# A change to a kernel

A Trainium2 kernel in Tile for eight cores. Each change is traced through the code before it is run; then its result is given, and at the end why.

## The inputs

From the reference program:

~~~python
D_MODEL = 1024
BATCH = 1
SEQ = 256
DEPTH = 2
CHUNK = 64
D_MIX = D_MODEL
D_POOL = D_MIX // 2
POOL_WINDOWS = (2, 4, 8, 16)
N_POOL_GROUPS = len(POOL_WINDOWS)
POOL_GROUP = D_POOL // N_POOL_GROUPS
D_MLSTM = D_MIX - D_POOL
N_MLSTM_HEADS = 4
MLSTM_HEAD_DIM = D_MLSTM // N_MLSTM_HEADS
CONV_WIDTH = 4
D_IN = D_POOL + 4 * D_MLSTM + 2 * N_MLSTM_HEADS
D_FF_DENSE = ((8 * D_MODEL // 3 + 127) // 128) * 128
N_EXPERTS = 8
TOP_K = 2
D_FF_EXPERT = 7 * D_MODEL // 2
N_DENSE_LAYERS = (DEPTH + 1) // 2
N_MOE_LAYERS = DEPTH // 2
ALPHA = (2 * DEPTH) ** 0.25
BETA = (8 * DEPTH) ** -0.25
LN_EPS = 1e-5
kernel_name = "hybrid_pool_mlstm_moe_deepnorm"
~~~

## The kernel

This version passes the check below. Parts that the changes do not touch are left out, as marked.

~~~python
from concourse import mybir
import concourse.bass as bass
AF = mybir.ActivationFunctionType
ALU = mybir.AluOpType
AX = mybir.AxisListType
bf = mybir.dt.bfloat16
f32 = mybir.dt.float32
i32 = mybir.dt.int32
M8 = ("core_a", "core_b", "hbm")
ALPHA = 4.0 ** 0.25
EPS = 1e-5
LNEXP = "natural_log_exp_and_others"
GROUPS = [list(range(8))]
# ... lines 14 to 23 left out
def kernel(tc, ins, outs):
    nc = tc.nc
    out = outs[0]
    V, S, G, T, SP = nc.vector, nc.scalar, nc.gpsimd, nc.tensor, nc.sync
    pid = nc.partition_id()
    hh = pid // 2
    pp = pid % 2
    NOSYNC = mybir.DependencyInfo(mybir.DependencyClass.NoSync, mybir.DependencyReason.DATA)
    SYNC = mybir.DependencyInfo(mybir.DependencyClass.Sync, mybir.DependencyReason.DATA)
    import contextlib
    es = contextlib.ExitStack()
    with es:
# ... lines 36 to 39 left out
        def ctile(shape, dt, name):
            return cp.tile(shape, dt, name=name)
        def act4(shape, dt, name):
            return ap_.tile(shape, dt, name=name, tag="act4", bufs=5)
# ... lines 44 to 50 stand in the diff
            if len(queue) >= DEPTH:
                tc.add_manual_dep(i.ins, queue[-DEPTH].ins.name, SYNC, reason="throttle")
            queue.append(i)
            return i
        x = ins["x"]
        xtok = act4([128, 2, 1024], bf, "xtok")
# ... lines 57 to 64 stand in the diff
        def win(l, col):
            return ins["w_in"][l].rearrange("(k p) f -> p k f", p=128)[:, :, bass.ds(hh * 128 + col, 128)]
# ... lines 67 to 73 left out
        def load_wout(l):
            load(E2[:, 2 + l], ins["w_out"][l].rearrange("(k p) f -> p k f", p=128))
# ... lines 76 to 92 stand in the diff
        identb = ctile([128, 128], bf, "identb")
        V.tensor_copy(identb[:], ident[:])
        ones = ctile([128, 128], f32, "ones")
        V.memset(ones[:], 1.0)
        onesd = ctile([128, 128], bf, "onesd")
        V.memset(onesd[:], 1.0 / 1024)
        onesb = ctile([128, 128], bf, "onesb")
# ... lines 100 to 102 left out
        epsc = ctile([128, 1], f32, "epsc")
# ... lines 104 to 108 left out
        tri = ctile([128, 128], f32, "tri")
        V.tensor_scalar(tri[:], dif[:, 128:256], 0.0, None, ALU.is_ge)
# ... lines 111 to 116 stand in the diff
        V.tensor_scalar(maskp[:], xd[:], 0.0, -1e30, ALU.is_lt, ALU.mult)
        w4 = ctile([128, 4], f32, "w4")
# ... lines 119 to 130 left out
            V.tensor_tensor(out=bt[:, i], in0=bt[:, i], in1=rcn[:], op=ALU.mult)
        V.tensor_scalar(xd[:], xd[:], 0.0, None, ALU.is_equal)
# ... lines 133 to 141 stand in the diff
        par = ctile([128, 160], f32, "par")
        V.tensor_copy(par[:], psP[:])
# ... lines 144 to 148 left out
        diag = ctile([128, 2, 2, 4, 128], bf, "diag")
        for l in range(2):
            for qk in range(2):
                for j in range(4):
                    V.tensor_scalar(diag[:, l, qk, j], identb[:], cw(l, j, qk), None, ALU.mult)
        bgsel = ctile([128, 4], f32, "bgsel")
        V.tensor_copy(bgsel[:].rearrange("p (m o) -> p m o", o=1), bgraw[:].rearrange("p (m c) -> p m c", c=4)[:, :, bass.ds(hh, 1)])
        gsel = ctile([128, 2, 8, 2], bf, "gsel")
        for l in range(2):
            V.tensor_copy(gsel[:, l].rearrange("p k (t o) -> p k t o", o=1), gw[:, l].rearrange("p k (t c) -> p k t c", c=4)[:, :, :, bass.ds(hh, 1)])
        pcol = lambda i, l, k: par[:, i * 16 + l * 8 + k: i * 16 + l * 8 + k + 1]
        xT = act4([128, 8, 256], bf, "xT")
        for b in range(2):
            pt = bank([128, 8, 128], bf, "ptx")
            for k in range(8):
                T.transpose(pt[:, k], xtok[:, b, k * 128:(k + 1) * 128], identb[:])
            (V.tensor_copy if b == 0 else S.copy)(xT[:, :, b * 128:(b + 1) * 128], pt[:])
        def seq_mm(items):
# ... lines 167 to 195 stand in the diff
            for z in range(2):
# ... lines 197 to 213 stand in the diff
        V.tensor_copy(hgb[:].rearrange("p (m o) -> p m o", o=1), par[:, 0:64].rearrange("p (m c) -> p m c", c=8)[:, :, bass.ds(pid, 1)])
        def mixer(l, XT, E, ln):
            U = E2[:, l]
            gs = gsel[:, l]
            psG = bank([128, 2, 2], f32, "psG")
# ... lines 219 to 226 stand in the diff
                for k in range(8):
                    main["g"].append((psG[:, b], XT[:, k, tk(b)], gs[:, k], b == 0 and k == 0))
# ... lines 229 to 231 left out
            for b in range(2):
                for k in range(8):
                    main["v"].append((psV[:, b], XT[:, k, tk(b)], E[:, k, 256:384], b == 0 and k == 0))
            for b in range(2):
# ... lines 236 to 255 stand in the diff
                V.tensor_copy(sto[:], st[:, bass.ds(pp * 128, 128)])
                fin = lambda o, a, r: T.matmul(o, a, r, start=False, stop=True, skip_group_check=True)
                for b in range(2):
                    fin(psG[:, b], st[:, tk(b)], sc[:, 640:642])
                for z in range(2):
                    fin(psQ[:, z], sc[:, tk(z)], st[:])
                for b in range(2):
# ... lines 263 to 268 stand in the diff
                    V.tensor_tensor(out=gat[:, b], in0=psG[:, b], in1=bgsel[:, 2 * l:2 * l + 2], op=ALU.add)
# ... lines 270 to 277 stand in the diff
            psB = bank([128, 2], f32, "psB")
            T.matmul(psB[:, 0:1], tri[:], lf[:, 0:1], start=True, stop=False, skip_group_check=True)
# ... lines 280 to 285 left out
            psR = bank([128, 256], f32, "psR")
            for b in range(2):
# ... lines 288 to 317 stand in the diff
            S.activation(sg[:, 256:384], psC[:, 0, own], AF.Exp, scale=-1.0, bias=ncb[:, 2 * l:2 * l + 1])
            S.activation(sg[:], sg[:], AF.Ln, bias=1.0)
# ... lines 320 to 339 left out
            so = tmp([128, 128], f32, "so")
# ... lines 341 to 348 left out
            psN = bank([128, 129], f32, "psN")
            for i in range(2):
                T.matmul(psN[:], wt[:, i], va[:, i, 0:129], start=i == 0, stop=i == 1)
            bst = tmp([128, 6], f32, "bst")
            V.bn_stats(bst[:], psN[:, 0:128])
# ... lines 354 to 369 stand in the diff
            dT = tmp([128, 128], bf, "dT")
            S.copy(dT[:], psD[:])
# ... lines 372 to 379 left out
            with tc.collective(replica_groups=GROUPS, shared_outs=[yg[:]], sems=1) as cc:
                (rv,) = cc.sems
                cc.remote_dma_broadcast_einops(yg[:], ys[:], remote_sem=rv, repeat="R p j t -> S p R j t")
                cc.wait_inc(rv, 16, acquire=[yg[:]])
            pX = bank([128, 256], f32, "pX")
            n = 0
            for j in range(2):
                for h in range(4):
# ... lines 388 to 402 stand in the diff
        WD = wp.tile([128, 3, 1024], bf, name="WD", tag="s4")
        for z in range(4):
            load(WG[:, 2 * z:2 * z + 2], ins["wg_dense"][0].rearrange("(k p) f -> p k f", p=128)[:, 2 * z:2 * z + 2])
        for z in range(4):
            load(WU[:, 2 * z:2 * z + 2], ins["wu_dense"][0].rearrange("(k p) f -> p k f", p=128)[:, 2 * z:2 * z + 2])
# ... lines 408 to 426 stand in the diff
            p = bank([128, 2, 256], f32, "pg%d" % j)
            pg.append(p)
# ... lines 429 to 449 stand in the diff
                T.matmul(pf[d // 2][:, d % 2], WD[0:n, j, d * 128:(d + 1) * 128], at[0:n, j], start=j == 0 and d % 2 == 0, stop=j == 2 and d % 2 == 1, skip_group_check=True)
        fs = act4([128, 8, 256], bf, "fs")
# ... lines 452 to 454 left out
        with tc.collective(replica_groups=GROUPS, shared_outs=[fr[:]], sems=1) as cc:
            (rv,) = cc.sems
            cc.remote_dma_broadcast_einops(fr[:], fs[:], remote_sem=rv, rearrange="R p S t -> S p R t")
            cc.wait_inc(rv, 16, acquire=[fr[:]])
        pa = bank([128, 256], f32, "pa")
# ... lines 460 to 477 stand in the diff
        for j in range(7):
            a = wp.tile([128, 8, 512], bf, name="cg%d" % j, tag=slots[3 * j])
# ... lines 480 to 483 left out
            for t, nm in ((a, "wg_exp"), (u, "wu_exp")):
                for z in range(4):
# ... lines 486 to 528 stand in the diff
        RT = act4([128, 8, 148], f32, "RT")
        with tc.collective(replica_groups=GROUPS, shared_outs=[RT[:]], sems=1) as cc:
            (rv,) = cc.sems
            cc.remote_dma_broadcast_einops(RT[:], rt[:], remote_sem=rv, repeat="R p f -> S p R f")
            cc.wait_inc(rv, 16, acquire=[RT[:]])
        tot = tmp([128, 2, 10], f32, "tot")
# ... lines 535 to 538 left out
        V.tensor_tensor(out=vr[:], in0=mu[:], in1=mu[:], op=ALU.mult)
# ... lines 540 to 553 left out
        V.tensor_tensor(out=sel[:], in0=lo[:, :, 0], in1=mx[:, :, 1], op=ALU.is_ge)
# ... lines 555 to 564 left out
        cnts = tmp([1, 2], i32, "cnts")
# ... lines 566 to 569 left out
        PB = tmp([128, 2, 256], bf, "PB", "nm")
        hT_tok = act4([128, 2, 1024], bf, "hT_tok")
# ... lines 572 to 576 left out
        V.tensor_tensor(out=dl[:], in0=lo[:, :, 0], in1=mx[:, :, 0], op=ALU.subtract)
        S.activation(cwt[:], dl[:], AF.Exp)
        V.tensor_tensor(out=dl[:], in0=mx[:, :, 1], in1=mx[:, :, 0], op=ALU.subtract)
# ... lines 580 to 582 left out
        V.tensor_tensor(out=cwt[:], in0=cwt[:], in1=dl[:], op=ALU.mult)
        V.tensor_tensor(out=cwt[:], in0=cwt[:], in1=sel[:], op=ALU.mult)
        n_reg = T.value_load(cnts[0:1, 0:1], min_val=1, max_val=256)
        w_reg = T.value_load(cnts[0:1, 1:2], min_val=1, max_val=512)
# ... lines 587 to 595 stand in the diff
                    T.matmul(pgt[:, z], hT_tok[:, b, k * 128:(k + 1) * 128], PB[:, b], start=z == 0 and b == 0, stop=z == 1 and b == 1, skip_group_check=True)
            for z in range(2):
                k = k2 * 2 + z
                if z == 0:
                    V.tensor_scalar(heT[:, k], pgt[:, z], pcol(0, 1, k), pcol(1, 1, k), ALU.mult, ALU.add)
# ... lines 601 to 672 stand in the diff
                    S.activation(os_[:, b, dh * 512:(dh + 1) * 512], pv, AF.Copy, scale=cwt[:, b:b + 1])
        orv = act4([128, 2, 1024], bf, "orv")
        with tc.collective(replica_groups=GROUPS, shared_outs=[orv[:]], sems=1) as cc:
            (rv,) = cc.sems
            cc.remote_dma_broadcast_einops(orv[:], os_[:], remote_sem=rv, rearrange="R (S q) b f -> S (R q) b f")
            cc.wait_inc(rv, 16, acquire=[orv[:]])
        pfi = yps[0][0]
        for dq in range(4):
            for b in range(2):
                T.matmul(pfi[dq * 32:(dq + 1) * 32, 0:256], selB[:, b], orv[:, b, dq * 256:(dq + 1) * 256], start=b == 0, stop=b == 1, skip_group_check=True)
        rf = tmp([128, 256], f32, "rf", "mean")
        st = tmp([128, 2], f32, "stf")
        V.scalar_tensor_tensor(rf[:], pfi[:, 0:256], 1.0, hres[:], ALU.mult, ALU.add, accum_out=st[:, 0:1])
        rq = tmp([128, 256], f32, "rq", "rstd")
        S.activation(rq[:], rf[:], AF.Square, accum_out=st[:, 1:2])
        pst = yps[0][1]
        T.matmul(pst[:, 0:2], gm[:], st[:], start=True, stop=True)
        mvf = tmp([128, 2], f32, "mvf")
        V.tensor_copy(mvf[:], pst[:, 0:2])
        vf = tmp([128, 1], f32, "vf")
        V.tensor_tensor(out=vf[:], in0=mvf[:, 0:1], in1=mvf[:, 0:1], op=ALU.mult)
        V.tensor_tensor(out=vf[:], in0=mvf[:, 1:2], in1=vf[:], op=ALU.subtract)
# ... lines 695 to 704 stand in the diff
            cc.remote_dma_broadcast_einops(oe[:], of[:], remote_sem=rv, repeat="R p f -> S p R f")
            cc.wait_inc(rv, 16, acquire=[oe[:]])
        n = 0
        for dq in range(4):
# ... lines 709 to 712 left out
~~~

## The check

Each version is built for the chip and then run in the instruction-level simulator with its race detector on. The run must end, and the outputs must be finite and agree with the reference within bounds. A version can fail by a data race, a semaphore race, a deadlock, NaN or inf, wrong values, a read of memory that it has not written, or a refusal by the build. The simulator fills memory that was never written with NaN and refuses most reads of bytes that still belong to an earlier tile. Tile gives a tile its slot at its first write; tiles of one tag take their slots in the order in which the code first writes them, while other ready work may be reordered; a deadlock over slots is found when the kernel is built. The race detector takes semaphore waits and drains, with what follows from them, as order. Queue order serves between TensorE's matmuls and transposes, except in the row-tile case below; on another engine it does not order a compute instruction's write after an earlier compute instruction's read, whatever the distance. It also counts as data races, when nothing orders them, two engines on one PSUM bank and 32-partition quadrant, reads included; two matmuls from different row tiles of one tiling mode into one bank and quadrant; and two Pool instructions in which different Q7 cores both read or both write the same 16 partitions, the cores being counted from each operand's start partition. A wait on an engine's compute instruction covers its earlier compute instructions. Most reads of SBUF or PSUM bytes last written under another tensor's name are refused, padding included.

## Change 1, to the kernel above

~~~diff
--- before.py
+++ after.py
@@ -44,7 +44,7 @@
         def tmp(shape, dt, name, tag=None, bufs=1):
             return tp.tile(shape, dt, name=name, tag=tag or name, bufs=bufs)
         S.preload_act_table_set(LNEXP)
-        DEPTH = 4
+        DEPTH = 3
         queue = []
         def load(dst, src):
             i = SP.dma_start(out=dst, in_=src)
@@ -57,8 +57,9 @@
         for b in range(2):
             load(xtok[:, b], x[0, b * 128:(b + 1) * 128, :])
         gw = ctile([128, 2, 8, 8], bf, "gw")
-        for l in range(2):
+        def load_gw(l):
             load(gw[:, l], ins["w_in"][l].rearrange("(k p) f -> p k f", p=128)[:, :, 2560:2568])
+        load_gw(0)
         E0 = wp.tile([128, 8, 512], bf, name="E0", tag="s0")
         E1 = wp.tile([128, 8, 512], bf, name="E1", tag="s1")
         E2 = wp.tile([128, 4, 8, 128], bf, name="E2", tag="e2")
@@ -76,17 +77,17 @@
         load_wout(0)
         parA = ctile([128, 128], bf, "parA")
         parB = ctile([32, 128], bf, "parB")
-        G.dma_start(out=parA[64:128], in_=ins["conv_w"][:, :, :].rearrange("l j (c p) -> (l j c) p", p=128))
-        G.dma_start(out=parB[0:16], in_=ins["conv_b"][:, :].rearrange("l (c p) -> (l c) p", p=128))
+        S.dma_start(out=parA[64:128], in_=ins["conv_w"][:, :, :].rearrange("l j (c p) -> (l j c) p", p=128))
+        S.dma_start(out=parB[0:16], in_=ins["conv_b"][:, :].rearrange("l (c p) -> (l c) p", p=128))
         bgraw = ctile([128, 16], bf, "bgraw")
-        G.dma_start(out=bgraw[:], in_=ins["b_gates"][:, :].flatten().partition_broadcast(128))
+        S.dma_start(out=bgraw[:], in_=ins["b_gates"][:, :].flatten().partition_broadcast(128))
         for i, nm in enumerate(("ln1_g", "ln1_b", "ln2_g", "ln2_b")):
-            G.dma_start(out=parA[i * 16:(i + 1) * 16], in_=ins[nm][:, :].rearrange("l (c p) -> (l c) p", p=128))
-        G.dma_start(out=parB[16:24], in_=ins["pool_scale"][:, :].rearrange("l (c p) -> (l c) p", p=128))
-        G.dma_start(out=parB[24:32], in_=ins["mlstm_g"][:, :].rearrange("l (c p) -> (l c) p", p=128))
+            S.dma_start(out=parA[i * 16:(i + 1) * 16], in_=ins[nm][:, :].rearrange("l (c p) -> (l c) p", p=128))
+        S.dma_start(out=parB[16:24], in_=ins["pool_scale"][:, :].rearrange("l (c p) -> (l c) p", p=128))
+        S.dma_start(out=parB[24:32], in_=ins["mlstm_g"][:, :].rearrange("l (c p) -> (l c) p", p=128))
         pw = ctile([128, 2, 128], bf, "pw")
         for l in range(2):
-            G.dma_start(out=pw[:, l], in_=ins["pool_w"][l, bass.ds(hh, 1)].rearrange("o c d -> (o c) d"))
+            S.dma_start(out=pw[:, l], in_=ins["pool_w"][l, bass.ds(hh, 1)].rearrange("o c d -> (o c) d"))
         ident = ctile([128, 128], f32, "ident")
         V.memset(ident[:], 1.0)
         G.affine_select(out=ident[:], in_=ident[:], pattern=[[1, 128]], compare_op=ALU.is_equal, fill=0.0, base=0, channel_multiplier=-1)
@@ -111,6 +112,8 @@
         trisb = ctile([128, 128], bf, "trisb")
         V.tensor_scalar(trisb[:], dif[:, 128:256], 0.0, None, ALU.is_gt)
         xd = tmp([128, 2, 128], f32, "xd", "scr", 2)
+        zerob = ctile([128, 512], bf, "zerob")
+        V.memset(zerob[:], 0.0)
         for i in range(2):
             V.tensor_copy(xd[:, i], dif[:, bass.ds(pp * 128 + (1 - i) * 128, 128)])
         maskp = ctile([128, 2, 128], f32, "maskp")
@@ -133,9 +136,9 @@
         band = ctile([128, 2, 128], bf, "band")
         V.tensor_tensor(out=band[:], in0=bt[:], in1=xd[:], op=ALU.subtract)
         ps = es.enter_context(contextlib.ExitStack())
-        pA = ps.enter_context(tc.psum_pool(name="psA", bufs=8))
+        pA = ps.enter_context(tc.psum_pool(name="psA", bufs=1))
         def bank(shape, dt, name):
-            return pA.tile(shape, dt, name=name, tag="b")
+            return pA.tile(shape, dt, name=name, tag="b", bufs=7)
         psP = bank([128, 160], bf, "psPar")
         T.transpose(psP[:, 0:128], parA[:], identb[:])
         T.transpose(psP[:, 128:160], parB[:], identb[0:32, 0:32])
@@ -167,29 +170,54 @@
             n = len(items)
             for i, (o, l, r, st) in enumerate(items):
                 T.matmul(o, l, r, start=st, stop=i == n - 1, skip_group_check=True)
-        def sums_of(R, nm):
-            sq = act4([128, 8, 256], bf, "sq" + nm)
-            V.tensor_tensor(out=sq[:, 0:5], in0=R[:, 0:5], in1=R[:, 0:5], op=ALU.mult)
-            S.activation(sq[:, 5:8], R[:, 5:8], AF.Square)
-            pm = bank([128, 2, 256], f32, "pm" + nm)
-            for i, t in enumerate((R, sq)):
-                for k in range(8):
-                    T.matmul(pm[:, i], onesd[:], t[:, k], start=i == 0 and k == 0, stop=i == 1 and k == 7, skip_group_check=True)
-            mean = tmp([128, 256], f32, "mean" + nm, "mean")
-            V.tensor_copy(mean[:], pm[:, 0])
-            m2 = tmp([128, 256], f32, "m2" + nm, "lns", 2)
-            S.activation(m2[:], pm[:, 0], AF.Square)
-            var = tmp([128, 256], f32, "var" + nm, "lns", 2)
-            V.tensor_tensor(out=var[:], in0=pm[:, 1], in1=m2[:], op=ALU.subtract)
-            V.tensor_scalar(var[:], var[:], 0.0, None, ALU.max)
-            S.activation(var[:], var[:], AF.Ln, bias=epsc[:, 0:1])
+        stc = ctile([128, 2, 2, 33], bf, "stc")
+        G.memset(stc[:], 0.0)
+        def exchange(rs, rb, nm):
+            rq = tmp([128, 256], bf, "rq" + nm, "rqb")
+            S.activation(rq[:], rb[:], AF.Square)
+            p4 = bank([128, 4], f32, "p4" + nm)
+            for b in range(2):
+                for z, t in enumerate((rb, rq)):
+                    T.matmul(p4[:, b * 2 + z:b * 2 + z + 1], t[:, b * 128:(b + 1) * 128], onesb[:, 0:1], start=b == 0 and z == 0, stop=b == 1 and z == 1, skip_group_check=True)
+            s4 = tmp([128, 4], f32, "s4" + nm)
+            V.tensor_copy(s4[:], p4[:])
+            dst = act4([128, 8, 256], bf, "R" + nm)
+            S4 = tmp([128, 8, 4], f32, "S4" + nm)
+            with tc.collective(replica_groups=GROUPS, shared_outs=[dst[:], S4[:]], sems=2) as cc:
+                rv, rw = cc.sems
+                cc.remote_dma_broadcast_einops(dst[:], rs[:], remote_sem=rv, repeat="R p t -> S p R t")
+                cc.remote_dma_broadcast_einops(S4[:], s4[:], remote_sem=rw, repeat="R p t -> S p R t")
+                cc.wait_inc(rv, 16, acquire=[dst[:]])
+                cc.wait_inc(rw, 16, acquire=[S4[:]])
+            return dst, S4
+        def stats(S4, zi, nm):
+            tot = tmp([128, 4], f32, "tot" + nm)
+            V.tensor_reduce(tot[:], S4[:].rearrange("p r s -> p s r"), axis=AX.X, op=ALU.add)
+            t4 = tot[:].rearrange("p (b s) -> p b s", s=2)
+            mean = tmp([128, 2], f32, "mc" + nm)
+            V.tensor_scalar(mean[:], t4[:, :, 0], 1.0 / 1024, None, ALU.mult)
+            var = tmp([128, 2], f32, "vc" + nm)
+            V.tensor_tensor(out=var[:], in0=mean[:], in1=mean[:], op=ALU.mult)
+            V.scalar_tensor_tensor(var[:], t4[:, :, 1], 1.0 / 1024, var[:], ALU.mult, ALU.subtract)
+            V.tensor_scalar(var[:], var[:], 0.0, EPS, ALU.max, ALU.add)
+            V.tensor_scalar(stc[:, zi, :, 0], mean[:], -1.0, None, ALU.mult)
+            S.activation(var[:], var[:], AF.Ln)
+            rcol = tmp([128, 2], f32, "rc" + nm)
+            S.activation(rcol[:], var[:], AF.Exp, scale=-0.5)
+            lastexp = S.activation(stc[:, zi, :, 32], var[:], AF.Exp, scale=0.5)
+            prs_ = bank([128, 256], f32, "prs" + nm)
+            for b in range(2):
+                T.matmul(prs_[:, b * 128:(b + 1) * 128], rcol[:, b:b + 1].to_broadcast([128, 128]), ident[:], start=b == 0, stop=b == 1, skip_group_check=True)
+            pst_ = bank([33, 256], bf, "pst" + nm)
+            for b in range(2):
+                T.transpose(pst_[:, b * 128:(b + 1) * 128], stc[:, zi, b], identb[:])
             rstd = tmp([128, 256], f32, "rstd" + nm, "rstd")
-            S.activation(rstd[:], var[:], AF.Exp, scale=-0.5)
+            V.tensor_copy(rstd[:], prs_[:])
             st = tmp([33, 256], bf, "st" + nm, "st")
-            G.memset(st[:], 0.0)
-            V.tensor_scalar(st[0:1, :], mean[0:1, :], -1.0, None, ALU.mult)
-            S.activation(st[32:33, :], var[32:33, :], AF.Exp, scale=0.5)
-            return mean, rstd, st
+            S.copy(st[:], pst_[:])
+            mr = tmp([128, 2], f32, "mr" + nm)
+            V.tensor_tensor(out=mr[:], in0=mean[:], in1=rcol[:], op=ALU.mult)
+            return rstd, rcol, st, mr, lastexp
         def gbcols(i, l, nm):
             t = tmp([128, 8, 33], bf, "gb" + nm, "gb")
             V.memset(t[:], 0.0)
@@ -197,17 +225,17 @@
                 V.tensor_copy(t[:, :, 32 * z:32 * z + 1], par[:, (i + z) * 16 + l * 8:(i + z) * 16 + l * 8 + 8].rearrange("p (k o) -> p k o", o=1))
             return t
         def fold(W, n, gb, sc, col):
-            pf = bank([33, 512], f32, "pf")
+            pf = pA.tile([33, 512], f32, name="pf", tag="f", bufs=1)
             for k in range(8):
                 T.matmul(pf[:, 0:n], gb[:, k], W[:, k], start=k == 0, stop=k == 7)
             V.tensor_copy(sc[:, col:col + n], pf[:, 0:n])
-        def scale_rows(W, i, l, eng):
-            for k in range(8):
-                eng.tensor_scalar(W[:, k], W[:, k], pcol(i, l, k), None, ALU.mult)
-        def own_norm(rown, mean, rstd, i, l, nm):
-            h = tmp([128, 256], f32, "hown" + nm, "hown", 2)
-            V.tensor_tensor(out=h[:], in0=rown[:], in1=mean[:], op=ALU.subtract)
-            V.tensor_tensor(out=h[:], in0=h[:], in1=rstd[:], op=ALU.mult)
+        def own_norm(rown, rstd, mr, i, l, nm):
+            pmr = bank([128, 256], f32, "pmr" + nm)
+            for b in range(2):
+                T.matmul(pmr[:, b * 128:(b + 1) * 128], mr[:, b:b + 1].to_broadcast([128, 128]), ident[:], start=b == 0, stop=b == 1, skip_group_check=True)
+            h = tmp([128, 256], f32, "hown" + nm, "hown", 1)
+            V.tensor_tensor(out=h[:], in0=rown[:], in1=rstd[:], op=ALU.mult)
+            V.tensor_tensor(out=h[:], in0=h[:], in1=pmr[:], op=ALU.subtract)
             V.tensor_scalar(h[:], h[:], hgb[:, i * 2 + l: i * 2 + l + 1], hgb[:, (i + 1) * 2 + l:(i + 1) * 2 + l + 1], ALU.mult, ALU.add)
             return h
         hgb = ctile([128, 8], f32, "hgb")
@@ -219,8 +247,6 @@
             psQ = bank([128, 2, 256], f32, "psQ")
             psV = bank([128, 4, 128], f32, "psV")
             psO = bank([128, 128], f32, "psO")
-            XO = tmp([128, 8, 128], bf, "XO", "aT", 2)
-            V.tensor_copy(XO[:], XT[:, :, bass.ds(pp * 128, 128)])
             tk = lambda b: slice(b * 128, (b + 1) * 128)
             main = {"g": [], "q": [], "v": [], "u": [], "o": []}
             for b in range(2):
@@ -236,20 +262,15 @@
                 for k in range(8):
                     main["u"].append((psV[:, 2 + b], XT[:, k, tk(b)], U[:, k], False))
             for k in range(8):
-                main["o"].append((psO[:], XO[:, k], E[:, k, 384:512], k == 0))
+                main["o"].append((psO[:], XT[:, k, bass.ds(pp * 128, 128)], E[:, k, 384:512], k == 0))
             if ln is None:
                 seq_mm(main["g"]); seq_mm(main["q"]); seq_mm(main["v"]); seq_mm(main["u"]); seq_mm(main["o"])
                 rcol = rco = None
             else:
-                mean, rstd, st, sc = ln
+                rstd, rcol, st, sc = ln
                 for n in "gqvuo":
                     for (o, a, r, s0) in main[n]:
                         T.matmul(o, a, r, start=s0, stop=False, skip_group_check=True)
-                pr = bank([128, 2], f32, "prc")
-                for b in range(2):
-                    T.matmul(pr[:, b:b + 1], rstd[0:1, tk(b)], ones[0:1, 0:1], start=b == 0, stop=b == 1, skip_group_check=True)
-                rcol = tmp([128, 2], f32, "rcol")
-                V.tensor_copy(rcol[:], pr[:])
                 rco = tmp([128, 1], f32, "rco")
                 V.tensor_copy(rco[:], rcol[:, bass.ds(pp, 1)])
                 sto = tmp([33, 128], bf, "sto")
@@ -263,6 +284,17 @@
                     fin(psV[:, b], st[:, tk(b)], sc[:, 256:384])
                     fin(psV[:, 2 + b], st[:, tk(b)], sc[:, 512:640])
                 fin(psO[:], sto[:], sc[:, 384:512])
+            zp = tmp([128, 2, 260], bf, "zp")
+            G.memset(zp[:, :, 0:4], 0.0)
+            for z in range(2):
+                if ln is None:
+                    (V.tensor_copy if z == 0 else S.copy)(zp[:, z, 4:260], psQ[:, z])
+                else:
+                    V.tensor_tensor(out=zp[:, z, 4:260], in0=psQ[:, z], in1=rstd[:], op=ALU.mult)
+            psC = bank([128, 2, 256], f32, "psC")
+            for z in range(2):
+                for j in range(4):
+                    T.matmul(psC[:, z], diag[:, l, z, j], zp[:, z, j + 1:j + 257], start=z == 0 and j == 0, stop=z == 1 and j == 3, skip_group_check=True)
             gat = tmp([128, 2, 2], f32, "gat")
             for b in range(2):
                 if ln is None:
@@ -270,8 +302,8 @@
                 else:
                     V.scalar_tensor_tensor(gat[:, b], psG[:, b], rcol[:, b:b + 1], bgsel[:, 2 * l:2 * l + 2], ALU.mult, ALU.add)
             e = tmp([128, 2], f32, "ge")
-            S.activation(e[:], gat[:, :, 1], AF.Abs)
-            S.activation(e[:], e[:], AF.Exp, scale=-1.0)
+            V.scalar_tensor_tensor(e[:], gat[:, :, 1], -1.0, gat[:, :, 1], ALU.mult, ALU.min)
+            S.activation(e[:], e[:], AF.Exp)
             S.activation(e[:], e[:], AF.Ln, bias=1.0)
             lf = tmp([128, 2], f32, "lf")
             V.scalar_tensor_tensor(lf[:], gat[:, :, 1], 0.0, e[:], ALU.min, ALU.subtract)
@@ -288,30 +320,21 @@
                 T.matmul(psR[:, tk(b)], acol[:, b:b + 1].to_broadcast([128, 128]), ident[:], start=b == 0, stop=b == 1, skip_group_check=True)
             mrep = tmp([128, 256], f32, "mrep")
             V.tensor_tensor_scan(mrep[:], psR[:], zeros[:], 0.0, ALU.max, ALU.max)
-            mown = tmp([128, 128], f32, "mown")
-            V.tensor_copy(mown[:], mrep[:, bass.ds(pp * 128, 128)])
+            mown = mrep[:, bass.ds(pp * 128, 128)]
             nm = tmp([128, 2, 128], f32, "nm")
             for i in range(2):
-                V.tensor_tensor(out=nm[:, i], in0=maskp[:, i], in1=mown[:], op=ALU.subtract)
+                V.tensor_tensor(out=nm[:, i], in0=maskp[:, i], in1=mown, op=ALU.subtract)
             ew = tmp([128, 2, 128], f32, "ew")
             for i in range(2):
                 S.activation(ew[:, i], nm[:, i], AF.Exp, bias=acol[:, i:i + 1])
             psM = bank([128, 1], f32, "psMc")
-            T.matmul(psM[:], mown[0:1, :], ones[0:1, 0:1], start=True, stop=True)
+            mrow = tmp([1, 128], f32, "mrow")
+            V.tensor_copy(mrow[:], mrep[0:1, bass.ds(pp * 128, 128)])
+            T.matmul(psM[:], mrow[:], ones[0:1, 0:1], start=True, stop=True)
             em = tmp([128, 1], f32, "em")
             V.tensor_tensor(out=em[:], in0=psM[:], in1=bcol[:, bass.ds(pp, 1)], op=ALU.add)
-            S.activation(em[:], em[:], AF.Exp, scale=-1.0)
-            zp = tmp([128, 2, 260], bf, "zp")
-            G.memset(zp[:, :, 0:4], 0.0)
-            for z in range(2):
-                if ln is None:
-                    (V.tensor_copy if z == 0 else S.copy)(zp[:, z, 4:260], psQ[:, z])
-                else:
-                    V.tensor_tensor(out=zp[:, z, 4:260], in0=psQ[:, z], in1=rstd[:], op=ALU.mult)
-            psC = bank([128, 2, 256], f32, "psC")
-            for z in range(2):
-                for j in range(4):
-                    T.matmul(psC[:, z], diag[:, l, z, j], zp[:, z, j + 1:j + 257], start=z == 0 and j == 0, stop=z == 1 and j == 3, skip_group_check=True)
+            V.tensor_scalar(em[:], em[:], -40.0, None, ALU.max)
+            S.activation(em[:], em[:], AF.Exp, scale=-2.0)
             sg = tmp([128, 384], f32, "sg")
             own = bass.ds(pp * 128, 128)
             S.activation(sg[:, 0:256], psC[:, 1], AF.Exp, scale=-1.0, bias=ncb[:, 2 * l + 1:2 * l + 2])
@@ -354,16 +377,17 @@
             mv = tmp([128, 2], f32, "mv")
             V.bn_aggr(mv[:], bst[:])
             dn = tmp([128, 1], f32, "dn")
-            S.activation(dn[:], psN[:, 128:129], AF.Abs)
-            V.tensor_scalar(dn[:], dn[:], em[:, 0:1], None, ALU.max)
-            V.tensor_scalar(dn[:], dn[:], dn[:, 0:1], EPS, ALU.mult, ALU.mult)
-            V.tensor_scalar(dn[:], dn[:], mv[:, 1:2], 1e-37, ALU.add, ALU.max)
+            dsq = tmp([128, 1], f32, "dsq")
+            V.tensor_copy(dsq[:], psN[:, 128:129])
+            V.tensor_scalar(dsq[:], dsq[:], dsq[:, 0:1], em[:, 0:1], ALU.mult, ALU.max)
+            V.tensor_scalar(dn[:], dsq[:], EPS, mv[:, 1:2], ALU.mult, ALU.add)
+            V.tensor_scalar(dn[:], dn[:], 1e-37, None, ALU.max)
             S.activation(dn[:], dn[:], AF.Ln)
             S.activation(dn[:], dn[:], AF.Exp, scale=-0.5)
             hn = tmp([128, 128], f32, "hnm")
-            V.tensor_scalar(hn[:], psN[:, 0:128], mv[:, 0:1], dn[:, 0:1], ALU.subtract, ALU.mult)
+            V.scalar_tensor_tensor(hn[:], psN[:, 0:128], mv[:, 0:1], so[:], ALU.subtract, ALU.mult)
             yb = tmp([128, 128], bf, "yb")
-            V.tensor_tensor(out=yb[:], in0=hn[:], in1=so[:], op=ALU.mult)
+            V.tensor_scalar(yb[:], hn[:], dn[:, 0:1], None, ALU.mult)
             psD = bank([128, 128], f32, "psD")
             for i in range(2):
                 T.matmul(psD[:], ut[:, i], band[:, i], start=i == 0, stop=i == 1)
@@ -388,15 +412,10 @@
                     T.matmul(pX[:].rearrange("p (a t) -> p a t", a=2), E2[:, 2 + l, j * 4 + h], yg[:, 2 * h:2 * h + 2, j], start=n == 0, stop=n == 7)
                     n += 1
             return pX
-        def allgather(src, nm):
-            dst = act4([128, 8, 256], bf, nm)
-            with tc.collective(replica_groups=GROUPS, shared_outs=[dst[:]], sems=1) as cc:
-                (rv,) = cc.sems
-                cc.remote_dma_broadcast_einops(dst[:], src[:], remote_sem=rv, repeat="R p t -> S p R t")
-                cc.wait_inc(rv, 16, acquire=[dst[:]])
-            return dst
         xown = tmp([128, 256], f32, "xown")
         V.tensor_copy(xown[:].rearrange("p (o t) -> p o t", o=1), xT[:, bass.ds(pid, 1), :])
+        xg = tmp([128, 256], f32, "xg")
+        V.tensor_scalar(xg[:], xown[:], ALPHA, hgb[:, 0:1], ALU.mult, ALU.mult)
         pX0 = mixer(0, xT, E0, None)
         WG = wp.tile([128, 8, 352], bf, name="WG", tag="s2")
         WU = wp.tile([128, 8, 352], bf, name="WU", tag="s3")
@@ -408,19 +427,20 @@
         for z in range(3):
             n = 128 if z < 2 else 96
             load(WD[0:n, z], ins["wd_dense"][0, z * 128:z * 128 + n, :])
+        load_gw(1)
         load_win(1, E1)
         load_wout(1)
+        r0 = tmp([128, 256], f32, "r0", "rown", 2)
+        rs = tmp([128, 256], bf, "rs0", "rs")
+        V.scalar_tensor_tensor(rs[:], pX0[:], hgb[:, 0:1], xg[:], ALU.mult, ALU.add)
+        rb = tmp([128, 256], bf, "rb0", "rb")
+        V.scalar_tensor_tensor(rb[:], xown[:], ALPHA, pX0[:], ALU.mult, ALU.add)
+        V.scalar_tensor_tensor(r0[:], xown[:], ALPHA, pX0[:], ALU.mult, ALU.add)
+        R0, S40 = exchange(rs, rb, "0")
         gb10 = gbcols(0, 0, "10")
         scf = ctile([33, 704], bf, "scf")
         fold(WG, 352, gb10, scf, 0)
         fold(WU, 352, gb10, scf, 352)
-        scale_rows(WG, 0, 0, V)
-        scale_rows(WU, 0, 0, V)
-        r0 = tmp([128, 256], f32, "r0", "rown", 2)
-        rs = tmp([128, 256], bf, "rs0")
-        V.scalar_tensor_tensor(rs[:], xown[:], ALPHA, pX0[:], ALU.mult, ALU.add)
-        V.scalar_tensor_tensor(r0[:], xown[:], ALPHA, pX0[:], ALU.mult, ALU.add)
-        R0 = allgather(rs, "R0")
         FT = [(0, 128), (128, 128), (256, 96)]
         pg = []
         for j, (f0, n) in enumerate(FT):
@@ -429,21 +449,32 @@
             for z, W in enumerate((WG, WU)):
                 for k in range(8):
                     T.matmul(p[0:n, z], W[:, k, f0:f0 + n], R0[:, k], start=z == 0 and k == 0, stop=False, skip_group_check=True)
-        mean0, rstd0, st0 = sums_of(R0, "0")
+        rstd0, _, st0, mr0, lexp = stats(S40, 0, "0")
+        pre = S.preload_act_table_set("silu_and_others")
+        tc.add_manual_dep(pre.ins, lexp.ins.name, NOSYNC, reason="table")
         for j, (f0, n) in enumerate(FT):
             for z in range(2):
                 T.matmul(pg[j][0:n, z], scf[:, z * 352 + f0:z * 352 + f0 + n], st0[:], start=False, stop=z == 1, skip_group_check=True)
         at = tmp([128, 3, 256], bf, "at")
         lastsilu = None
         for j, (f0, n) in enumerate(FT):
-            g = tmp([128, 256], f32, "fg", bufs=3)
+            g = tmp([128, 256], f32, "fg", bufs=2)
             V.tensor_tensor(out=g[0:n], in0=pg[j][0:n, 0], in1=rstd0[0:n], op=ALU.mult)
-            lastsilu = S.activation(g[0:n], g[0:n], AF.Silu)
-            V.tensor_tensor(out=g[0:n], in0=g[0:n], in1=rstd0[0:n], op=ALU.mult)
-            V.tensor_tensor(out=at[0:n, j], in0=g[0:n], in1=pg[j][0:n, 1], op=ALU.mult)
+            gs_ = tmp([128, 256], bf, "gsl", bufs=3)
+            lastsilu = S.activation(gs_[0:n], g[0:n], AF.Silu)
+            u_ = tmp([128, 256], bf, "gup", bufs=2)
+            V.tensor_tensor(out=u_[0:n], in0=pg[j][0:n, 1], in1=rstd0[0:n], op=ALU.mult)
+            V.tensor_tensor(out=at[0:n, j], in0=gs_[0:n], in1=u_[0:n], op=ALU.mult)
         pre = S.preload_act_table_set(LNEXP)
         tc.add_manual_dep(pre.ins, lastsilu.ins.name, NOSYNC, reason="table")
-        h0 = own_norm(r0, mean0, rstd0, 0, 0, "0")
+        h0 = own_norm(r0, rstd0, mr0, 0, 0, "0")
+        hg0 = tmp([128, 256], f32, "hg0", "xg")
+        V.tensor_scalar(hg0[:], h0[:], ALPHA, hgb[:, 4:5], ALU.mult, ALU.mult)
+        gb20 = gbcols(2, 0, "20")
+        sci = ctile([33, 642], bf, "sci")
+        fold(E1, 512, gb20, sci, 0)
+        fold(E2[:, 1], 128, gb20, sci, 512)
+        fold(gsel[:, 1], 2, gb20, sci, 640)
         pf = [bank([128, 2, 256], f32, "pfd%d" % i) for i in range(4)]
         for j, (f0, n) in enumerate(FT):
             for d in range(8):
@@ -460,18 +491,12 @@
         for r in range(8):
             T.matmul(pa[:], identb[:], fr[:, r], start=r == 0, stop=r == 7)
         r2 = tmp([128, 256], f32, "r2", "rown", 2)
-        rs2 = tmp([128, 256], bf, "rs2")
-        V.scalar_tensor_tensor(rs2[:], h0[:], ALPHA, pa[:], ALU.mult, ALU.add)
+        rs2 = tmp([128, 256], bf, "rs2", "rs")
+        V.scalar_tensor_tensor(rs2[:], pa[:], hgb[:, 4:5], hg0[:], ALU.mult, ALU.add)
+        rb2 = tmp([128, 256], bf, "rb2", "rb")
+        V.scalar_tensor_tensor(rb2[:], h0[:], ALPHA, pa[:], ALU.mult, ALU.add)
         V.scalar_tensor_tensor(r2[:], h0[:], ALPHA, pa[:], ALU.mult, ALU.add)
-        R2 = allgather(rs2, "R2")
-        gb20 = gbcols(2, 0, "20")
-        sci = ctile([33, 642], bf, "sci")
-        fold(E1, 512, gb20, sci, 0)
-        fold(E2[:, 1], 128, gb20, sci, 512)
-        fold(gsel[:, 1], 2, gb20, sci, 640)
-        scale_rows(E1, 2, 0, V)
-        scale_rows(E2[:, 1], 2, 0, V)
-        scale_rows(gsel[:, 1], 2, 0, V)
+        R2, S42 = exchange(rs2, rb2, "2")
         CH = []
         slots = ["x%d" % i for i in range(10)] + ["s2", "s3", "s4", "s0", "s1", "e2"] + ["x%d" % i for i in range(5)]
         si = 0
@@ -486,43 +511,66 @@
                     load(t[:, 2 * z:2 * z + 2], ins[nm][0, 0].rearrange("(k p) f -> p k f", p=128)[:, 2 * z:2 * z + 2, fsl])
             for z in range(4):
                 load(d[:, z], ins["wd_exp"][0, 0, j * 512 + z * 128:j * 512 + (z + 1) * 128, :])
-        mean2, rstd2, st2 = sums_of(R2, "2")
-        x1 = own_norm(r2, mean2, rstd2, 2, 0, "2")
-        pX1 = mixer(1, R2, E1, (mean2, rstd2, st2, sci))
+        rstd2, rcol2, st2, mr2, _ = stats(S42, 1, "2")
+        pX1 = mixer(1, R2, E1, (rstd2, rcol2, st2, sci))
+        x1 = own_norm(r2, rstd2, mr2, 2, 0, "2")
         wr = ctile([128, 8, 8], bf, "wr")
         G.dma_start(out=wr[:], in_=ins["w_router"][0].rearrange("(k p) e -> p k e", p=128))
         brow = ctile([128, 8], bf, "brow")
         G.dma_start(out=brow[:], in_=ins["b_router"][0, :].partition_broadcast(128))
         lnrep = ctile([128, 4, 256], bf, "lnrep")
         for i, nm in enumerate(("ln1_g", "ln1_b", "ln2_g", "ln2_b")):
-            for q in range(4):
-                G.dma_start(out=lnrep[q * 32:(q + 1) * 32, i], in_=ins[nm][1, q * 256:(q + 1) * 256].partition_broadcast(32))
+            G.dma_start(out=lnrep[:, i], in_=ins[nm][1].rearrange("(q f) -> q f", q=4).unsqueeze(1).to_broadcast([4, 32, 256]))
         gwr = ctile([128, 2, 8, 8], f32, "gwr")
+        gws = ctile([128, 2, 8], f32, "gws")
         for z in range(2):
-            for k in range(8):
-                G.tensor_scalar(gwr[:, z, k], wr[:, k], pcol(z, 1, k), None, ALU.mult)
+            V.tensor_tensor(out=gwr[:, z], in0=wr[:], in1=par[:, z * 16 + 8:z * 16 + 16].unsqueeze(2).to_broadcast([128, 8, 8]), op=ALU.mult)
+            V.tensor_reduce(gws[:, z], gwr[:, z].rearrange("p k e -> p e k"), axis=AX.X, op=ALU.add)
         pse = bank([128, 2, 8], f32, "pse")
-        for z in range(2):
-            for k in range(8):
-                T.matmul(pse[:, z], ones[:], gwr[:, z, k], start=z == 0 and k == 0, stop=z == 1 and k == 7, skip_group_check=True)
+        T.matmul(pse[:].rearrange("p z e -> p (z e)"), ones[:], gws[:].rearrange("p z e -> p (z e)"), start=True, stop=True)
         nse = ctile([128, 8], f32, "nse")
         V.tensor_scalar(nse[:], pse[:, 0], -1.0, None, ALU.mult)
         ce = ctile([128, 8], f32, "ce")
         V.tensor_tensor(out=ce[:], in0=pse[:, 1], in1=brow[:], op=ALU.add)
-        gwo = ctile([128, 9], f32, "gwo")
+        gwo = ctile([128, 9], bf, "gwo")
         V.memset(gwo[:], 1.0)
-        V.tensor_copy(gwo[:, 0:8].rearrange("p (o e) -> p o e", o=1), gwr[:, 0, bass.ds(pid, 1), :])
+        gwf = ctile([128, 8], f32, "gwf")
+        V.tensor_copy(gwf[:].rearrange("p (o e) -> p o e", o=1), gwr[:, 0, bass.ds(pid, 1), :])
+        V.tensor_copy(gwo[:, 0:8], gwf[:])
+        gwl = ctile([128, 8], bf, "gwl")
+        V.tensor_tensor(out=gwl[:], in0=gwf[:], in1=gwo[:, 0:8], op=ALU.subtract)
+        selT = ctile([128, 2, 32], bf, "selT")
+        selB = ctile([128, 2, 32], bf, "selB")
+        s16 = ctile([128, 16], f32, "s16")
+        V.memset(selT[:], 0.0)
+        V.memset(selB[:], 0.0)
+        V.tensor_reduce(s16[:], ident[:].rearrange("p (r q) -> p q r", q=16), axis=AX.X, op=ALU.add)
+        for b in range(2):
+            V.tensor_copy(selT[:, b, b * 16:(b + 1) * 16], ident[:, bass.ds(pid * 16, 16)])
+            V.tensor_copy(selB[:, b, b * 16:(b + 1) * 16], s16[:])
+        gm = ctile([128, 128], f32, "gm")
+        V.tensor_reduce(gm[:, 0:32], ident[:].rearrange("p (r q) -> p q r", q=32), axis=AX.X, op=ALU.add)
+        V.tensor_scalar(gm[:, 0:32], gm[:, 0:32], 1.0 / 1024, None, ALU.mult)
+        for q in range(1, 4):
+            V.tensor_copy(gm[:, q * 32:(q + 1) * 32], gm[:, 0:32])
         r1 = tmp([128, 256], f32, "r1", "rown", 2)
         V.scalar_tensor_tensor(r1[:], x1[:], ALPHA, pX1[:], ALU.mult, ALU.add)
-        r1q = tmp([128, 256], f32, "r1q", "mrep")
-        S.activation(r1q[:], r1[:], AF.Square)
-        ptk = bank([128, 2, 128], f32, "ptk")
+        rb1 = tmp([128, 256], bf, "rb1", "rb")
+        V.scalar_tensor_tensor(rb1[:], x1[:], ALPHA, pX1[:], ALU.mult, ALU.add)
+        rl1 = tmp([128, 256], bf, "rl1", "rs")
+        V.tensor_tensor(out=rl1[:], in0=r1[:], in1=rb1[:], op=ALU.subtract)
+        r1q = tmp([128, 256], bf, "r1q", "rqb")
+        S.activation(r1q[:], rb1[:], AF.Square)
+        ptk = bank([128, 2, 128], bf, "ptk")
         for b in range(2):
-            T.transpose(ptk[:, b], r1[:, b * 128:(b + 1) * 128], ident[:])
+            T.transpose(ptk[:, b], rb1[:, b * 128:(b + 1) * 128], identb[:])
         pl = bank([128, 2, 10], f32, "pl")
         for b in range(2):
-            T.matmul(pl[:, b, 0:9], r1[:, b * 128:(b + 1) * 128], gwo[:], start=b == 0, stop=False, skip_group_check=True)
-            T.matmul(pl[:, b, 9:10], r1q[:, b * 128:(b + 1) * 128], ones[:, 0:1], start=False, stop=b == 1, skip_group_check=True)
+            bs = slice(b * 128, (b + 1) * 128)
+            T.matmul(pl[:, b, 0:9], rb1[:, bs], gwo[:], start=b == 0, stop=False, skip_group_check=True)
+            T.matmul(pl[:, b, 0:8], rb1[:, bs], gwl[:], start=False, stop=False, skip_group_check=True)
+            T.matmul(pl[:, b, 9:10], r1q[:, bs], onesb[:, 0:1], start=False, stop=False, skip_group_check=True)
+            T.matmul(pl[:, b, 0:9], rl1[:, bs], gwo[:], start=False, stop=b == 1, skip_group_check=True)
         rt = tmp([128, 148], f32, "rt")
         S.copy(rt[:, 0:128].bitcast(bf), ptk[:].rearrange("p b d -> p (b d)"))
         V.tensor_copy(rt[:, 128:148], pl[:].rearrange("p b s -> p (b s)"))
@@ -587,9 +635,23 @@
         shn, shw = T.shape_register(0), T.shape_register(1)
         T.move_shape([shn], [[(1, n_reg)]])
         T.move_shape([shw], [[(1, w_reg)]])
+        vw_reg = V.value_load(cnts[0:1, 1:2], min_val=1, max_val=512)
+        vhw = V.shape_register(0)
+        V.move_shape([vhw], [[(1, vw_reg)]])
+        aw_reg = S.value_load(cnts[0:1, 1:2], min_val=1, max_val=512)
+        ahw = S.shape_register(0)
+        S.move_shape([ahw], [[(1, aw_reg)]])
+        ps.close()
+        pB = es.enter_context(tc.psum_pool(name="psB", bufs=1, reuse_waits="tile"))
+        gu = [pB.tile([128, 2, 256], f32, name="gu%d" % i) for i in range(4)]
+        yps = [[pB.tile([128, 512], f32, name="yp%d%d" % (s, d)) for d in range(2)] for s in range(2)]
+        prs = yps[0][0]
+        for dq in range(4):
+            for b in range(2):
+                T.matmul(prs[dq * 32:(dq + 1) * 32, 0:256], selT[:, b], hT_tok[:, b, dq * 256:(dq + 1) * 256], start=b == 0, stop=b == 1, skip_group_check=True)
         heT = act4([128, 8, 256], bf, "heT")
         for k2 in range(4):
-            pgt = bank([128, 2, 256], f32, "pgt")
+            pgt = gu[k2]
             for z in range(2):
                 k = k2 * 2 + z
                 for b in range(2):
@@ -601,72 +663,63 @@
                 else:
                     S.activation(heT[:, k], pgt[:, z], AF.Identity, scale=pcol(0, 1, k), bias=pcol(1, 1, k))
         PT = tmp([128, 2, 256], bf, "PT", "ew")
+        ptt = yps[0][1][:].bitcast(bf)
         for st_ in range(2):
-            ptt = bank([128, 256], bf, "ptt")
-            for b in range(2):
-                T.transpose(ptt[:, b * 128:(b + 1) * 128], PB[:, b, st_ * 128:(st_ + 1) * 128], identb[:])
-            V.tensor_copy(PT[:, st_], ptt[:])
-        selT = ctile([128, 2, 32], bf, "selT")
-        selB = ctile([128, 2, 32], bf, "selB")
-        s16 = ctile([128, 16], f32, "s16")
-        V.memset(selT[:], 0.0)
-        V.memset(selB[:], 0.0)
-        V.tensor_reduce(s16[:], ident[:].rearrange("p (r q) -> p q r", q=16), axis=AX.X, op=ALU.add)
-        for b in range(2):
-            V.tensor_copy(selT[:, b, b * 16:(b + 1) * 16], ident[:, bass.ds(pid * 16, 16)])
-            V.tensor_copy(selB[:, b, b * 16:(b + 1) * 16], s16[:])
-        gm = ctile([128, 128], f32, "gm")
-        V.tensor_reduce(gm[:, 0:32], ident[:].rearrange("p (r q) -> p q r", q=32), axis=AX.X, op=ALU.add)
-        V.tensor_scalar(gm[:, 0:32], gm[:, 0:32], 1.0 / 1024, None, ALU.mult)
-        for q in range(1, 4):
-            V.tensor_copy(gm[:, q * 32:(q + 1) * 32], gm[:, 0:32])
-        prs = bank([128, 256], f32, "prs")
-        for dq in range(4):
-            for b in range(2):
-                T.matmul(prs[dq * 32:(dq + 1) * 32, :], selT[:, b], hT_tok[:, b, dq * 256:(dq + 1) * 256], start=b == 0, stop=b == 1, skip_group_check=True)
+            for b in range(2):
+                T.transpose(ptt[:, st_ * 256 + b * 128:st_ * 256 + (b + 1) * 128], PB[:, b, st_ * 128:(st_ + 1) * 128], identb[:])
+        V.tensor_copy(PT[:].rearrange("p s t -> p (s t)"), ptt[:, 0:512])
+        for d in range(2):
+            T.matmul(yps[1][d][:], zerob[:, 0:128], zerob[:], start=True, stop=True)
         hres = tmp([128, 256], f32, "hres", "xown")
-        V.tensor_tensor(out=hres[:], in0=prs[:], in1=lnrep[:, 0], op=ALU.mult)
+        V.tensor_tensor(out=hres[:], in0=prs[:, 0:256], in1=lnrep[:, 0], op=ALU.mult)
         V.tensor_tensor(out=hres[:], in0=hres[:], in1=lnrep[:, 1], op=ALU.add)
         V.tensor_scalar(hres[:], hres[:], ALPHA, None, ALU.mult)
-        ps.close()
-        pB = es.enter_context(tc.psum_pool(name="psB", bufs=1, reuse_waits="tile"))
-        gu = [pB.tile([128, 2, 256], f32, name="gu%d" % i) for i in range(4)]
-        yps = [[pB.tile([128, 512], f32, name="yp%d%d" % (s, d)) for d in range(2)] for s in range(2)]
-        for t in gu:
-            V.memset(t[:], 0.0)
-        for d in range(2):
-            V.memset(yps[1][d][:], 0.0)
-        for j in range(7):
+        pre = S.preload_act_table_set("silu_and_others")
+        yb = act4([128, 2, 1024], bf, "ybe")
+        G.memset(yb[:, 1], 0.0)
+        aTs = {}
+        def gate_up(fi):
+            j, f = fi // 4, fi % 4
             a, u, d = CH[j]
-            aT = tmp([128, 4, 256], bf, "aT", bufs=2)
-            for f in range(4):
-                fi = j * 4 + f
-                p = gu[fi % 4]
-                for z, W in enumerate((a, u)):
-                    for k in range(8):
-                        T.matmul(p[:, z].shape_from_register(shn), W[:, k, f * 128:(f + 1) * 128], heT[:, k].shape_from_register(shn),
-                                 start=z == 0 and k == 0, stop=z == 1 and k == 7, skip_group_check=True)
-                s = tmp([128, 256], f32, "ms", "fg", 3)
-                lastsilu = S.activation(s[:], p[:, 0], AF.Silu)
-                V.tensor_tensor(out=aT[:, f], in0=s[:], in1=p[:, 1], op=ALU.mult)
-            for f in range(4):
-                fi = j * 4 + f
-                for dh in range(2):
-                    T.matmul(yps[0][dh][:], aT[:, f, 0:128], d[:, f, dh * 512:(dh + 1) * 512], start=fi == 0, stop=fi == 27, skip_group_check=True)
-                    T.matmul(yps[1][dh][:].shape_from_register(shw), aT[:, f, 128:256], d[:, f, dh * 512:(dh + 1) * 512].shape_from_register(shw), start=fi == 0, stop=fi == 27, skip_group_check=True)
+            p = gu[fi % 4]
+            for z, W in enumerate((a, u)):
+                for k in range(8):
+                    T.matmul(p[:, z].shape_from_register(shn), W[:, k, f * 128:(f + 1) * 128], heT[:, k].shape_from_register(shn),
+                             start=z == 0 and k == 0, stop=z == 1 and k == 7, skip_group_check=True)
+            s = tmp([128, 256], bf, "ms", "gsl", 3)
+            act = S.activation(s[:], p[:, 0], AF.Silu)
+            aT = tmp([128, 256], bf, "aT", bufs=6)
+            V.tensor_tensor(out=aT[:], in0=s[:], in1=p[:, 1], op=ALU.mult)
+            aTs[fi] = aT
+            return act
+        def down(fi):
+            j, f = fi // 4, fi % 4
+            d = CH[j][2]
+            aT = aTs.pop(fi)
+            for dh in range(2):
+                T.matmul(yps[0][dh][:], aT[:, 0:128], d[:, f, dh * 512:(dh + 1) * 512], start=fi == 0, stop=fi == 27, skip_group_check=True)
+            for dh in range(2):
+                T.matmul(yps[1][dh][:].shape_from_register(shw), aT[:, 128:256], d[:, f, dh * 512:(dh + 1) * 512].shape_from_register(shw), start=fi == 0, stop=fi == 27, skip_group_check=True)
+        with tc.manual_schedule(engines={mybir.EngineType.PE}):
+            for fi in range(28):
+                lastsilu = gate_up(fi)
+                if fi >= 2:
+                    down(fi - 2)
+            down(26)
+            down(27)
         pre = S.preload_act_table_set(LNEXP)
         tc.add_manual_dep(pre.ins, lastsilu.ins.name, NOSYNC, reason="table")
-        yb = act4([128, 2, 1024], bf, "ybe")
-        for s in range(2):
-            for dh in range(2):
-                (V.tensor_copy if dh == 0 else S.copy)(yb[:, s, dh * 512:(dh + 1) * 512], yps[s][dh][:])
+        V.tensor_copy(yb[:, 0, 0:512], yps[0][0][:])
+        S.copy(yb[:, 0, 512:1024], yps[0][1][:])
+        V.tensor_copy(yb[:, 1, 0:512].shape_from_register(vhw), yps[1][0][:].shape_from_register(vhw))
+        S.activation(yb[:, 1, 512:1024].shape_from_register(ahw), yps[1][1][:].shape_from_register(ahw), AF.Copy)
         os_ = act4([128, 2, 1024], bf, "os")
         for b in range(2):
             for dh in range(2):
                 po = gu[b * 2 + dh]
                 pv = po[:].rearrange("p a t -> p (a t)")
-                for s in range(2):
-                    T.matmul(pv, PT[:, s, b * 128:(b + 1) * 128], yb[:, s, dh * 512:(dh + 1) * 512], start=s == 0, stop=s == 1, skip_group_check=True)
+                T.matmul(pv, PT[:, 0, b * 128:(b + 1) * 128], yb[:, 0, dh * 512:(dh + 1) * 512], start=True, stop=False, skip_group_check=True)
+                T.matmul(pv.shape_from_register(shw), PT[:, 1, b * 128:(b + 1) * 128], yb[:, 1, dh * 512:(dh + 1) * 512].shape_from_register(shw), start=False, stop=True, skip_group_check=True)
                 if dh == 0:
                     V.tensor_scalar(os_[:, b, dh * 512:(dh + 1) * 512], pv, cwt[:, b:b + 1], None, ALU.mult)
                 else:
@@ -695,10 +748,9 @@
         V.tensor_scalar(vf[:], vf[:], 0.0, None, ALU.max)
         S.activation(vf[:], vf[:], AF.Ln, bias=epsc[:, 0:1])
         S.activation(vf[:], vf[:], AF.Exp, scale=-0.5)
-        V.tensor_scalar(rf[:], rf[:], mvf[:, 0:1], vf[:, 0:1], ALU.subtract, ALU.mult)
-        V.tensor_tensor(out=rf[:], in0=rf[:], in1=lnrep[:, 2], op=ALU.mult)
+        V.scalar_tensor_tensor(rf[:], rf[:], mvf[:, 0:1], lnrep[:, 2], ALU.subtract, ALU.mult)
         of = tmp([128, 256], bf, "of")
-        V.tensor_tensor(out=of[:], in0=rf[:], in1=lnrep[:, 3], op=ALU.add)
+        V.scalar_tensor_tensor(of[:], rf[:], vf[:, 0:1], lnrep[:, 3], ALU.mult, ALU.add)
         oe = act4([128, 8, 256], bf, "oe")
         with tc.collective(replica_groups=GROUPS, shared_outs=[oe[:]], sems=1) as cc:
             (rv,) = cc.sems
~~~

### Trace

1. The hunks in order.
 - Load throttle: `DEPTH = 3`.
 - `gw` loading becomes `def load_gw(l)`, with `load_gw(0)` called at once. `load_gw(1)` comes much later, after `mixer(0, ...)`.
 - Parameter DMAs for `parA`, `parB`, `bgraw`, `pw` move from the Pool queue to ACT.
 - New `zerob` [128,512] bf16.
 - PSUM pool A: tag "b" with 7 slots, tag "f" with 1.
 - `sums_of` becomes `exchange` and `stats`: `stc`, `s4`, `S4`, two semaphores in one collective.
 - `fold` uses tag "f". `scale_rows` is dropped. `own_norm` takes `mr`.
 - Mixer: `XO` dropped, `zp`/`psC` moved up, `mown` is now a view, `em` squared, `dsq` new.
 - FFN: gain put into `rs`, folds of E1 moved earlier, bf16 `gsl`/`gup`.
 - Router: bf16 high and low parts, `selT`/`gm` moved up.
 - Experts: pool B opened earlier, `gu`/`yps` reused, register-shaped copies on V and S, manual PE order.
 - Tail: fused normalisation.

2. Throttle and queues. `load` adds a SYNC edge to `queue[-DEPTH]`; with 3 it waits on the third-last load, which is always an earlier one, so no cycle arises. A plain DMA from ACT is HWDGE according to the Trainium skill, and none of the moved DMAs casts by what is printed: the `parA` and `bgraw` tiles are bf16, as they were on Pool, where a cast would have been legal. The input dtypes are not printed in the excerpt. `load(gw...)` runs on SP into bf16 from the same dictionary, which supports bf16 inputs.

3. `gw`. Who writes `gw[:, 1]` before its first read? The writer is `load(gw[:, l], ins["w_in"][l]...)` inside `load_gw`. The calls are `load_gw(0)` beside the definition, and `load_gw(1)` after the `WD` loads, just before `load_win(1, E1)`.
 The reader is in setup: `for l in range(2):` then `V.tensor_copy(gsel[:, l]..., gw[:, l]...[:, :, :, bass.ds(hh, 1)])`. It is printed in the kernel and is in no hunk.
 Trip l=0 reads `gw[:, 0]`, 64 bf16 per partition, written by the first call. Trip l=1 reads elements 64 to 127 of each partition, in columns picked by `hh`. In code order this read precedes `mixer(0)`, so it precedes `load_gw(1)`.

4. Could the read be ordered after the load all the same? Tile takes dependencies from the order in which instructions are traced. The copy is traced first, so the later DMA is a write after read and waits for the copy, not the reverse. Could an omitted line call `load_gw(1)` earlier? The name is introduced by this diff, and omitted lines are untouched, so none can. Could another tile's write stand in? `gw` is a `ctile` with its own name, and no other printed line writes it. The second half is therefore unwritten at the copy on every schedule, on all eight cores.

5. Consequence. `gsel[:, 1]` receives those bytes. It is used by `fold(gsel[:, 1], 2, gb20, sci, 640)` and as `gs` in `mixer(1, ...)`, into `psG` and the gates. No line rewrites `gsel` after the late load. Unwritten memory is NaN, so the NaN would pass through the matmuls to layer 1; the first event is the read itself, in setup.

6. PSUM slots in pool A. Seven "b" plus one "f" make 8 banks, each tile at most 2 KiB. In `mixer`, first writes run psG, psQ, psV, psO, psC, psB, psR: seven. psM is the eighth and needs a release; psG is read by `gat` and psQ by `zp`, both independent of psM, so a slot comes free. In the FFN, pg0 to pg2 stay open while `prs0`, `pst0` and later `pmr0` are written: six, and the first writes of `pfd0..3` need `at[:, 0]`, so they follow the release of pg0. No cycle.

7. `exchange` and `stats` numbers. `p4[:, b*2+z]` is a token column: lhsT `t[:, b*128:(b+1)*128]` has M=128, rhs is one column. Column 0 has start; the other three are fresh columns with their bits cleared, so they overwrite. `onesb`'s value is in a left-out line. The rank sum gives `tot`, then mean, then E[x²]−mean². `rcol.to_broadcast` against `ident` places rcol[t] in column t of every row. The transpose of `stc` yields rows 0 and 32 with −mean and std, the other rows zero by `G.memset(stc[:], 0.0)`. `dst` and `S4` each have their own semaphore and acquire.

8. Gain algebra. `rs` = g·pX0 + (ALPHA·g)·xown, so R0 carries g and unscaled `WG` is right; `rb` is without g and feeds the statistics. For R2 `hgb[:, 4:5]` is index 2·2+0, ln2_g of layer 0. The folds use unscaled weights, as they must.

9. Mixer arithmetic. `min(-f, f)` is −|f|. `em` clamped at −40 gives exp(80), about 5.5e34, finite in fp32. `dsq` is max(n², em²), the square of the earlier maximum. Each two-tensor Vector instruction checked has at most one PSUM input: `hn` takes psN with `so`, `h` takes pmr with SBUF `h`.

10. Experts. Are `gu` columns past `n_reg` unwritten now that the memsets are gone? `pgt = gu[k2]` receives two full 256-column gathers in each of four trips, so all four banks are written whole before `gate_up(0)`. `yps[1][d]` is filled by the `zerob` matmul over 512 columns. `yb[:, 1]` is zeroed by Pool before the register-shaped copies. `aT` has 6 slots; at fi=2 the live ones are 0, 1 and 2, and the last trips leave 26 and 27, so no shortage. `ptt` columns 0 to 511 in bf16 are all written in aligned pairs, and `prs` covers four quadrants of 256 columns before `hres` reads.

11. Tags. `hown` with one slot: `h0` is last read by `rs2`, `rb2`, `r2`; `x1` comes after the second exchange. `xg`/`hg0` and `rs`/`rl1` follow the same pattern with earlier readers ahead. Whether V and S accept shape registers is builder behaviour; the printed lines do not decide it.

12. Weighing. The only certain fault is in steps 3 to 5: half of `gw` is read by the `gsel` copy before its load is even traced. It stands in setup and occurs on every schedule. A check that only notices the value would report the NaN, but the event is a read of never-written memory. The forecast is a failure by that read.

Verdict before the run: it reads memory that it has not written, or goes out of bounds (chance of passing: 4 in 100).

### Result

The version read memory that it had not written, or went out of bounds.

~~~text
concourse.bass_interp.WorkerFailure: Worker process crashed during simulation: 1 (exit code 1), 2 (exit code 1), 3 (exit code 1), 4 (exit code 1), 5 (exit code 1), 6 (exit code 1), 7 (exit code 1), 8 (exit code 1)
Worker 1 raised RuntimeError: Attempt to read data for sbuf tensor gw_117 (id: 7) accessed memory that's uninitialized
(The other workers' errors are in this exception's `raised`, and on stderr.)
~~~

## Trying a fix

Steps 3 to 5 of the trace found this fault. Tensor `gw_117` in the message is `gw`; its id 7 and worker number 1 add nothing, since all eight workers crash. The repair must let trip 1 of the `gsel` copy follow `load_gw(1)`, before `fold(gsel[:, 1], ...)`.

~~~diff
--- before.py
+++ after.py
@@ -158,6 +158,7 @@
         V.tensor_copy(bgsel[:].rearrange("p (m o) -> p m o", o=1), bgraw[:].rearrange("p (m c) -> p m c", c=4)[:, :, bass.ds(hh, 1)])
         gsel = ctile([128, 2, 8, 2], bf, "gsel")
-        for l in range(2):
+        def pick_gsel(l):
             V.tensor_copy(gsel[:, l].rearrange("p k (t o) -> p k t o", o=1), gw[:, l].rearrange("p k (t c) -> p k t c", c=4)[:, :, :, bass.ds(hh, 1)])
+        pick_gsel(0)
         pcol = lambda i, l, k: par[:, i * 16 + l * 8 + k: i * 16 + l * 8 + k + 1]
         xT = act4([128, 8, 256], bf, "xT")
@@ -471,4 +472,5 @@
         hg0 = tmp([128, 256], f32, "hg0", "xg")
         V.tensor_scalar(hg0[:], h0[:], ALPHA, hgb[:, 4:5], ALU.mult, ALU.mult)
+        pick_gsel(1)
         gb20 = gbcols(2, 0, "20")
         sci = ctile([33, 642], bf, "sci")
~~~

Each half of `gw` is now loaded before its copy is traced, and `gsel[:, 1]` is filled before `fold` and `mixer(1, ...)` read it. Layer 0 reads only `gsel[:, 0]`. No tile or slot is added; one Vector copy waits for a load that depends only on earlier loads. The main risk is a second fault, since the first run stopped in setup and the exchange, the register-shaped copies and the reused banks have not been exercised. Chance of passing: 72 in 100.

The patched version passed the check.

The run confirms that `gw[:, 1]` was the fault: with trip 1 of the copy traced behind `load_gw(1)`, the patched version passes in the simulator; it was not run on a chip. The patch cures the fault and adds only the order that the copy's data needs. The deferred load stays; only trip 1 of the copy leaves setup. The pass proves no other hunk alone.

## Why change 1 failed

The rule comes from the check's text: a version can fail by a read of memory that it has not written. Before the change, one loop loaded both halves of `gw` ahead of the two-trip copy, and that protected it. On a chip the copy would take leftover SBUF bytes into layer 1's gate weights, and no printed line rewrites `gsel[:, 1]`; wrong gates follow from the code (not run).

The trace in hindsight. Step 3 decided it, by setting the call of `load_gw(1)` against the unchanged two-trip copy; step 4 closed the escape through dependency order.

Step 3 is false in its count: `bass.ds(hh, 1)` takes one of the four columns c for each k and t, so each trip reads 16 of the 64 bf16 of its half, not all 64; the verdict does not turn on it. Step 11 is false in naming `rs2` among the last readers of `h0`: `rs2` reads `pa`, `hgb` and `hg0`, and the last readers of `h0` are `rb2` and `r2`. Its conclusion on the slot stands.

Steps 2 and 7 left input dtypes and `onesb`'s value to unprinted lines, and step 11 left shape registers on V and S to the builder. The patched version keeps all of these and passes, so in the simulator those doubts close.

To carry over. When a change defers the load of any part of a tile, list every reader of that part, in unchanged setup loops too, and check that each is traced after the deferred load.
